# A change to a kernel

A Trainium2 kernel in Tile for eight cores. Each change is traced through the code before it is run; then its result is given, and at the end why.

## The inputs

From the reference program:

~~~python
D_MODEL = 2048
BATCH = 1
SEQ = 512
DEPTH = 1
HEAD_DIM = 64
MIX_WIDTH = D_MODEL
SWA_WIDTH = 3 * MIX_WIDTH // 8
SWA_HEADS = SWA_WIDTH // HEAD_DIM
SWA_KV_HEADS = SWA_HEADS // 3
SWA_GROUP = SWA_HEADS // SWA_KV_HEADS
WINDOW = 128
SWA_BLOCK = 128
REL_BUCKETS = 32
REL_MAX_DIST = 128
GLA_WIDTH = 3 * MIX_WIDTH // 8
GLA_HEADS = 4
GLA_DV = GLA_WIDTH // GLA_HEADS
GLA_DK = GLA_DV // 2
GLA_LOWRANK = 16
GLA_CHUNK = 64
GATE_NORMALIZER = 16.0
GATE_LOG_MIN = -1.0
SB_WIDTH = MIX_WIDTH - SWA_WIDTH - GLA_WIDTH
SB_HEADS = SB_WIDTH // HEAD_DIM
SB_BLOCK = 128
D_FF = 4 * D_MODEL
RMS_EPS = 1e-6
NEG_INF = -1e30
PROJ_SIZES = (
    SWA_WIDTH, SWA_KV_HEADS * HEAD_DIM, SWA_KV_HEADS * HEAD_DIM,
    GLA_HEADS * GLA_DK, GLA_HEADS * GLA_DK, GLA_WIDTH, GLA_WIDTH, GLA_LOWRANK,
    SB_WIDTH, SB_WIDTH, SB_WIDTH,
)
PROJ_WIDTH = sum(PROJ_SIZES)
kernel_name = 'hybrid_swa_gla_stickbreak_block'
_drawn_inputs = setup_float32
def setup_float32(seed: int = 0) -> dict:
    key = jax.random.key(0)
    ks = jax.random.split(key, 15)
    f32 = jnp.float32
    def nrm(k, shape, scale):
        return jax.random.normal(k, shape, f32) * scale
    def gain(k, shape):
        return 1.0 + 0.05 * jax.random.normal(k, shape, f32)
    return {
        'x': nrm(ks[0], (BATCH, SEQ, D_MODEL), 1.0),
        'norm_mix': gain(ks[1], (DEPTH, D_MODEL)),
        'w_in': nrm(ks[2], (DEPTH, D_MODEL, PROJ_WIDTH), D_MODEL ** -0.5),
        'swa_sinks': nrm(ks[3], (DEPTH, SWA_HEADS), 0.5),
        'rel_bias': nrm(ks[4], (REL_BUCKETS, SWA_HEADS), 0.5),
        'gla_gate_w': nrm(ks[5], (DEPTH, GLA_LOWRANK, GLA_HEADS * GLA_DK), GLA_LOWRANK ** -0.5),
        'gla_gate_b': nrm(ks[6], (DEPTH, GLA_HEADS * GLA_DK), 0.1),
        'gla_norm': gain(ks[7], (DEPTH, GLA_DV)),
        'swa_out_norm': gain(ks[8], (DEPTH, SWA_WIDTH)),
        'sb_out_norm': gain(ks[9], (DEPTH, SB_WIDTH)),
        'w_out': nrm(ks[10], (DEPTH, MIX_WIDTH, D_MODEL), MIX_WIDTH ** -0.5),
        'norm_mlp': gain(ks[11], (DEPTH, D_MODEL)),
        'w_mlp_in': nrm(ks[12], (DEPTH, D_MODEL, D_FF), D_MODEL ** -0.5),
        'w_mlp_out': nrm(ks[13], (DEPTH, D_FF, D_MODEL), D_FF ** -0.5),
        'norm_final': gain(ks[14], (D_MODEL,)),
    }
def setup_float32(seed=0):
    import zlib
    import numpy as np
    out = dict(_drawn_inputs(seed))
    spreads = {}
    factors = {'swa_sinks': 5.782,
     'gla_gate_b': 4.081,
     'gla_norm': 10.212,
     'sb_out_norm': 7.697,
     'swa_out_norm': 4.263,
     'norm_mlp': 2.99}
    for name, (base, spread) in spreads.items():
        noise = np.random.default_rng([zlib.crc32(name.encode()), seed]).standard_normal(out[name].shape)
        drawn = base * np.exp(spread * noise) if base else spread * noise
        out[name] = __import__('jax').numpy.asarray(drawn.astype(out[name].dtype))
    for name, factor in factors.items():
        out[name] = (out[name] * factor).astype(out[name].dtype)
    return out
def setup_inputs():
    return {k: jnp.asarray(v).astype(jnp.bfloat16) for k, v in setup_float32(0).items()}
~~~

## The kernel

This version passes the check below.

~~~python
import math
import contextlib
import numpy as np
import ml_dtypes
from concourse import mybir
import concourse.bass as bass
BF = mybir.dt.bfloat16
F32 = mybir.dt.float32
AF = mybir.ActivationFunctionType
OP = mybir.AluOpType
AX = mybir.AxisListType
ALLC = ("core_a", "core_b", "hbm")
GRP = ("core_a", "core_b")
NEG = -1e30
EPS = 1e-6
GROUPS = [list(range(8))]
def input_shard_spec():
    return {
        "x": (None, None, ALLC),
        "swa_sinks": (None, GRP),
        "rel_bias": (None, GRP),
        "gla_gate_w": (None, None, GRP),
        "gla_gate_b": (None, GRP),
        "gla_norm": (None, "hbm"),
        "swa_out_norm": (None, GRP),
        "sb_out_norm": (None, ALLC),
        "norm_mix": (None, ALLC),
        "w_out": (None, None, ALLC),
        "norm_mlp": (None, ALLC),
        "w_mlp_in": (None, None, ALLC),
        "w_mlp_out": (None, None, ALLC),
        "norm_final": (ALLC,),
    }
def _bucket_of_distance():
    d = np.arange(128)
    ratio = np.log(np.maximum(d, 1).astype(np.float32) / np.float32(16)) / np.float32(math.log(128 / 16))
    large = np.minimum(16 + (ratio * 16).astype(np.int32), 31)
    return np.where(d < 16, d, large)
def _constants():
    i = np.arange(128)
    ident = np.eye(128)
    flip = np.eye(128)[::-1]
    negtri = -(i[:, None] >= i[None, :]).astype(np.float64)
    zmask = np.where(i[:, None] >= i[None, :], NEG, 0.0)
    glam = ((i[:, None] // 64 == i[None, :] // 64) & (i[:, None] <= i[None, :])).astype(np.float64)
    first = np.zeros((128, 2))
    first[:, 0] = NEG
    big = np.concatenate([ident, flip, negtri, zmask, glam, first], 1)
    r = np.arange(33)[:, None]
    one = np.ones((1, 128))
    selall = np.where(r < 8, 1.0, 0.0) * one
    selg = np.where((r < 8) & (r // 2 == (i[None, :] // 16) // 2), 1.0, 0.0)
    selh0 = np.where((r < 8) & (r % 2 == 0), 1.0, 0.0) * one
    selh1 = np.where((r < 8) & (r % 2 == 1), 1.0, 0.0) * one
    onehot = np.zeros((33, 384))
    bk = _bucket_of_distance()
    for m in range(384):
        dist = 255 - m
        onehot[bk[dist] if 0 <= dist < 128 else 32, m] = 1.0
    small = np.concatenate([selall, selg, selh0, selh1, onehot], 1)
    return big.astype(ml_dtypes.bfloat16), small.astype(ml_dtypes.bfloat16)
def kernel(tc, ins, outs):
    nc = tc.nc
    big, small = _constants()
    dbig = nc.inline_tensor(big, name="consts_a")
    dsmall = nc.inline_tensor(small, name="consts_b")
    pid = nc.partition_id()
    grp = pid // 2
    hf = pid % 2
    x2 = ins["x"][0]
    win = ins["w_in"][0].rearrange("(k p) f -> p k f", p=128)
    est = contextlib.ExitStack()
    with est:
        cst = est.enter_context(tc.sbuf_pool(name="cst", bufs=1))
        ps = est.enter_context(tc.psum_pool(name="ps", bufs=1))
        early = contextlib.ExitStack()
        wk = early.enter_context(tc.sbuf_pool(name="wk", bufs=1))
        ex = early.enter_context(tc.sbuf_pool(name="ex", bufs=1))
        C = cst.tile([128, big.shape[1]], BF, name="C")
        xoc = cst.tile([128, 4, 256], BF, name="xoc")
        gmr = cst.tile([2, 128], BF, name="gmr")
        xr = x2.rearrange("(t p) f -> p t f", p=128)
        nc.scalar.dma_start(out=xoc[:], in_=xr)
        nc.scalar.dma_start(out=C[:, 0:128], in_=dbig[:, 0:128])
        wT1 = ex.tile([128, 16, 112], BF, name="wT1")
        xo = ex.tile([128, 2, 528], BF, name="xo")
        nc.sync.dma_start(out=xo[:, :, 512:528], in_=win[:, bass.ds(pid * 2, 2), 3584:3600])
        nc.scalar.dma_start(out=gmr[:], in_=ins["norm_mix"][0].rearrange("(k p) -> k p", p=128))
        ident, flip, negtri, zmask, glam = [C[:, k * 128:(k + 1) * 128] for k in range(5)]
        D = cst.tile([33, small.shape[1]], BF, name="D")
        nc.gpsimd.dma_start(out=D[:], in_=dsmall[:, :])
        selall, selg, selh0, selh1 = [D[0:8, k * 128:(k + 1) * 128] for k in range(4)]
        onehot = D[:, 512:896]
        rb = cst.tile([33, 3], BF, name="rb")
        nc.gpsimd.memset(rb[32:33, :], NEG)
        nc.gpsimd.dma_start(out=rb[0:32, :], in_=ins["rel_bias"][:, :])
        gtb = cst.tile([96, 1], F32, name="gtb")
        nc.gpsimd.dma_start(out=gtb[:], in_=ins["gla_gate_b"][0].unsqueeze(1))
        gtb = gtb[:]
        gtw = cst.tile([128, 96], BF, name="gtw")
        nc.gpsimd.dma_start(out=gtw[96:112, :], in_=ins["gla_gate_w"][0])
        ones = cst.tile([128, 128], BF, name="ones")
        nc.vector.memset(ones[:], 1.0)
        negones = cst.tile([128, 128], BF, name="negones")
        nc.vector.memset(negones[:], -1.0)
        ones32 = cst.tile([128, 128], F32, name="ones32")
        nc.vector.memset(ones32[:], 1.0)
        eps1 = cst.tile([128, 1], F32, name="eps1")
        nc.vector.memset(eps1[:], EPS)
        ident32 = cst.tile([128, 128], F32, name="ident32")
        nc.vector.tensor_copy(ident32[:], ident)
        def rsqrt(out, in_, tmp, scale, bias):
            nc.scalar.activation(tmp, in_, AF.Ln, scale=scale, bias=bias[:])
            nc.scalar.activation(out, tmp, AF.Exp, scale=-0.5)
        mSB = cst.tile([128, 4, 512], BF, name="mSB")
        mGL = cst.tile([128, 6, 512], BF, name="mGL")
        mSA = cst.tile([128, 8, 256], BF, name="mSA")
        mSC = cst.tile([64, 8, 256], BF, name="mSC")
        tSB = cst.tile([8, 512], BF, name="tSB")
        tGL = cst.tile([8, 512], BF, name="tGL")
        tSW = cst.tile([8, 256], BF, name="tSW")
        wo = ins["w_out"][0]
        woSB = cst.tile([128, 4, 256], BF, name="woSB")
        woGL = cst.tile([128, 6, 256], BF, name="woGL")
        woSA = cst.tile([128, 4, 256], BF, name="woSA")
        woSC = cst.tile([64, 4, 256], BF, name="woSC")
        w1 = cst.tile([128, 16, 1024], BF, name="w1")
        mid = cst
        def pt(tag, shape, dtype=F32):
            return ps.tile(shape, dtype, name=tag, tag=tag, bufs={"pj": 2, "tr": 2, "a": 4}[tag])
        def warm(n, after, tag):
            p = pt(tag, [128, 512])
            with tc.issue_after(after):
                for _ in range(n):
                    w = nc.tensor.matmul(p[:], lhsT=ident, rhs=xoc[:, 0:2], start=True, stop=True)
            return w.ins
        Tr = wk.tile([128, 3, 256], BF, name="Tr")
        xT = ex.tile([128, 2, 8, 528], BF, name="xT")
        sqg = ex.tile([128, 8, 4], F32, name="sqg")
        wT2 = ex.tile([128, 16, 128], BF, name="wT2")
        wPa = ex.tile([128, 16, 128], BF, name="wPa")
        wPb = ex.tile([128, 16, 160], BF, name="wPb")
        wT3 = ex.tile([128, 16, 128], BF, name="wT3")
        wT5 = ex.tile([128, 16, 128], BF, name="wT5")
        wT4 = ex.tile([128, 16, 128], BF, name="wT4")
        def ldw(dst, off, n):
            nc.sync.dma_start(out=dst, in_=win[:, :, bass.ds(off, n)])
        ldw(wT3[:, :, 0:64], pid * 64 + 3600, 64)
        ldw(wT3[:, :, 64:128], pid * 64 + 4112, 64)
        nc.scalar.preload_act_table_set("natural_log_exp_and_others")
        class Exchange:
            def __init__(self, outs_, n):
                self.cm = tc.collective(replica_groups=GROUPS, shared_outs=outs_, sems=n)
                self.cc = self.cm.__enter__()
                self.k = 0
            def send(self, outs_in):
                sem = self.cc.sems[self.k]
                self.k += 1
                inc = 0
                for o, i, kind, pat in outs_in:
                    kw_ = {kind: pat[0], "sizes": pat[1]} if isinstance(pat, tuple) else {kind: pat}
                    inc += self.cc.remote_dma_broadcast_einops(o, i, remote_sem=sem, **kw_)
                    self.last = self.cc.last_trigger.ins
                self.cc.wait_inc(sem, inc, acquire=[o for o, _, _, _ in outs_in])
            def close(self):
                self.cm.__exit__(None, None, None)
        xc = Exchange([xT[:], sqg[:]], 3)
        pp = pt("a", [128, 512], BF)
        nc.tensor.transpose(pp[:, 0:2], gmr[:], ident[0:2, 0:2])
        gmix = wk.tile([128, 2], F32, name="gmix")
        nc.vector.tensor_copy(gmix[:], pp[:, 0:2])
        ss = wk.tile([128, 4], F32, name="ss")
        sqj = wk.tile([128, 512], BF, name="sqj", tag="sq1")
        for t in range(4):
            nc.scalar.activation(sqj[:, 0:256], xoc[:, t, :], AF.Square, accum_out=ss[:, t:t + 1])
        for c in range(2):
            p = pt("tr", [128, 2, 512], BF)
            for t in range(4):
                tp = nc.tensor.transpose(p[:, 0, t * 128:(t + 1) * 128], xoc[:, t, c * 128:(c + 1) * 128], ident)
            nc.vector.tensor_scalar(xo[:, c, 0:512], p[:, 0, :], gmix[:, c:c + 1], None, OP.mult)
            xc.send([(xT[:, c], xo[:, c], "repeat", "R p f -> S p R f")])
            if c == 0:
                xc.send([(sqg[:], ss[:], "repeat", "R p f -> S p R f")])
        xsent = xc.last
        xc.close()
        scr = nc.dram_tensor("toe_scr", [3, 384], BF)
        def toeplitz():
            pb = pt("a", [128, 512])
            tm = nc.tensor.matmul(pb[0:3, 0:384], lhsT=rb[:], rhs=onehot, start=True, stop=True)
            vec = wk.tile([3, 384], BF, name="vec")
            nc.vector.tensor_copy(vec[:], pb[0:3, 0:384])
            with tc.issue_after(xsent):
                nc.gpsimd.dma_start(out=scr[:], in_=vec[:])
            nc.vector.tensor_tensor(wT1[0:1, 0, 0:1], xo[0:1, 1, 0:1], vec[0:1, 0:1], OP.add)
            return tm.ins
        with tc.issue_after(warm(6, tp.ins, "pj")):
            warm(4, toeplitz(), "pj")
        w4 = win.rearrange("p (R c) f -> p c R f", c=2)
        wT1c = wT1[:].rearrange("p (R c) f -> p c R f", c=2)
        hold = nc.sync.dma_start(out=wT1c[:, 0, :, 0:96], in_=w4[:, 0, :, bass.ds(grp * 96 + 1280, 96)])
        order = contextlib.ExitStack()
        order.enter_context(tc.issue_after(hold.ins))
        nc.sync.dma_start(out=wT1c[:, 1, :, 0:96], in_=w4[:, 1, :, bass.ds(grp * 96 + 1280, 96)])
        nc.sync.dma_start(out=C[:, 128:], in_=dbig[:, 128:])
        ldw(wT5[:, :, 0:64], grp * 192 + 128, 64)
        ldw(wT5[:, :, 64:128], grp * 64 + 768, 64)
        ldw(wT4[:], grp * 192, 128)
        ldw(wT2[:, :, 0:96], grp * 96 + 1664, 96)
        ldw(wT2[:, :, 96:128], pid * 96 + 2880, 32)
        trd = nc.sync.dma_start(out=Tr[:], in_=bass.AP(scr, 0, [[1, 128], [384, 3], [1, 256]]))
        order.close()
        order.enter_context(tc.issue_after(trd.ins))
        ldw(wPa[:, :, 0:64], pid * 64 + 4624, 64)
        ldw(wPa[:, :, 64:128], pid * 96 + 2816, 64)
        ldw(wPb[:, :, 0:96], pid * 96 + 2048, 96)
        ldw(wPb[:, :, 96:160], grp * 64 + 1024, 64)
        for j in range(4):
            nc.sync.dma_start(out=woSB[:, j, :], in_=wo[1536:2048].rearrange("(R j p) n -> j R p n", j=4, p=16)[j])
        for j in range(6):
            nc.sync.dma_start(out=woGL[:, j, :], in_=wo[768:1536].rearrange("(R j p) n -> j R p n", j=6, p=16)[j])
        wog = wo[0:768].rearrange("(g r) n -> r g n", r=192)
        nc.sync.dma_start(out=woSA[:], in_=wog[0:128])
        nc.sync.dma_start(out=woSC[:], in_=wog[128:192])
        w1r = ins["w_mlp_in"][0].rearrange("(k p) f -> p k f", p=128)
        w1c, w1rc = [t.rearrange("p (R c) f -> p c R f", c=2) for t in (w1[:], w1r)]
        def load_w1(c, R, eng=nc.sync):
            eng.dma_start(out=w1c[:, c, R:R + 2], in_=w1rc[:, c, R:R + 2])
        for c, R in ((0, 0), (0, 2), (0, 4), (0, 6), (1, 0), (1, 2)):
            load_w1(c, R)
        order.close()
        scanm = wk.tile([96, 512], BF, name="scanm")
        nc.gpsimd.memset(scanm[:], 1.0)
        nc.gpsimd.memset(scanm[:].rearrange("p (n c) -> p n c", c=64)[:, :, 0:1], 0.0)
        sst = wk.tile([128, 4], F32, name="sst")
        nc.vector.tensor_reduce(sst[:], sqg[:].rearrange("p r t -> p t r"), axis=AX.X, op=OP.add)
        prm = cst.tile([128, 12], F32, name="prm")
        gfin = cst.tile([128, 256], BF, name="gfin")
        nc.vector.tensor_copy(prm[:], sst[:, 0:1].to_broadcast([128, 12]))
        nc.vector.tensor_copy(gfin[:, 0:1], sst[:, 0:1])
        def col(at, ap, n, reps=1):
            t = prm[0:n, at:at + reps]
            nc.gpsimd.dma_start(out=t, in_=ap)
            return t
        sn2 = prm[:, 0:6]
        for i in range(2):
            col(i * 3, ins["swa_sinks"][0].unsqueeze(0).to_broadcast([128, 3]), 128, 3)
        gsb = col(6, ins["sb_out_norm"][0].unsqueeze(1), 64)
        ggl = col(7, ins["gla_norm"][0].unsqueeze(1), 96)
        gsa = col(8, ins["swa_out_norm"][0][0:128].unsqueeze(1), 128)
        gsc = col(9, ins["swa_out_norm"][0][128:192].unsqueeze(1), 64)
        gmlp = col(10, ins["norm_mlp"][0].rearrange("(k p) -> p k", p=128), 128, 2)
        nc.gpsimd.dma_start(out=gfin[:], in_=ins["norm_final"][:].unsqueeze(0).to_broadcast([128, 256]))
        rt = wk.tile([128, 4], F32, name="rt")
        rsqrt(rt[:], sst[:], sst[:], 1.0 / 2048, eps1)
        KO = [2 * R + c for c in range(2) for R in range(8)]
        pe_ = []
        def projT(w, m, rhs, n, mid_=None):
            p = pt("pj", [128, 512])
            for n_, k in enumerate(KO):
                mm_ = nc.tensor.matmul(p[0:m, 0:n], lhsT=w[:, k, 0:m], rhs=rhs(xT[:, k % 2, k // 2, 0:512]), start=(n_ == 0), stop=(n_ == 15))
                pe_[:] = [mm_.ins]
                if n_ == 7 and mid_:
                    mid_()
            return p
        def full(k):
            return k
        J = ("R (j p) f -> S (R p) j f", {"p": 16})
        ROW = "R p f -> S (R p) f"
        xc = Exchange([tGL[:], mGL[:], tSB[:], mSB[:], mSA[:], mSC[:], tSW[:]], 6)
        rB = wk.tile([128, 512], F32, name="rB")
        def token_scales():
            with tc.issue_after(pe_[0]):
                dg = wk.tile([128, 512], F32, name="dg", tag="dgenb")
                for t in range(4):
                    nc.vector.tensor_scalar(dg[:, t * 128:(t + 1) * 128], ident32[:], rt[:, t:t + 1], None, OP.mult)
                prB = pt("tr", [128, 512])
                nc.tensor.matmul(prB[:], lhsT=ones32[:], rhs=dg[:], start=True, stop=True)
                nc.vector.tensor_copy(rB[:], prB[:])
        p = projT(wT3, 128, full, 512, token_scales)
        qs = wk.tile([64, 512], BF, name="qs")
        ks = wk.tile([64, 512], BF, name="ks")
        nc.vector.scalar_tensor_tensor(qs[:], p[0:64, :], 0.125, rB[0:64], OP.mult, OP.mult)
        nc.vector.tensor_tensor(ks[:], p[64:128, :], rB[64:128], OP.mult)
        zt = [pt("a", [128, 512]) for _ in range(3)]
        zv = [zt[0][:, 0:512], zt[1][:, 0:384], zt[2][:, 0:256], zt[2][:, 256:384]]
        az = [wk.tile([128, n], F32, name=f"az{n}") for n in (512, 384, 256, 128)]
        sp = [wk.tile([128, n], BF, name=f"sp{n}") for n in (512, 384, 256, 128)]
        wz = [wk.tile([128, n], BF, name=f"wz{n}") for n in (512, 384, 256, 128)]
        for j in range(3, -1, -1):
            with (tc.issue_after(zi.ins) if j == 2 else contextlib.nullcontext()):
                zi = nc.tensor.matmul(zv[j], lhsT=ks[:, j * 128:(j + 1) * 128], rhs=qs[:, j * 128:], start=(j != 2), stop=False, skip_group_check=True)
            nc.tensor.matmul(zv[j][:, 0:128], lhsT=ident, rhs=zmask, start=False, stop=True, skip_group_check=True)
            nc.scalar.activation(az[j][:], zv[j], AF.Abs)
            nc.scalar.activation(az[j][:], az[j][:], AF.Exp, scale=-1.0)
            nc.scalar.activation(az[j][:], az[j][:], AF.Ln, bias=1.0)
            nc.vector.scalar_tensor_tensor(sp[j][:], zv[j], 0.0, az[j][:], OP.max, OP.add)
        for c in range(2):
            nc.vector.tensor_copy(wT1[:].rearrange("p (R c) f -> p c R f", c=2)[:, c, :, 96:112], xT[:, c, :, 512:528])
        with tc.issue_after(pe_[0]):
            p = projT(wT1, 112, full, 512)
        qg = wk.tile([128, 512], BF, name="qg")
        nc.vector.tensor_tensor(qg[0:112], p[0:112, :], rB[0:112], OP.mult)
        pg = pt("a", [128, 512])
        nc.tensor.matmul(pg[0:96, :], lhsT=gtw[96:112, :], rhs=qg[96:112, :], start=True, stop=True)
        ga = wk.tile([96, 512], F32, name="ga")
        nc.scalar.activation(ga[:], pg[0:96, :], AF.Abs, bias=gtb)
        gm = wk.tile([96, 512], F32, name="gm")
        nc.vector.tensor_scalar(gm[:], pg[0:96, :], gtb, 0.0, OP.add, OP.min)
        nc.scalar.activation(ga[:], ga[:], AF.Exp, scale=-1.0)
        nc.scalar.activation(ga[:], ga[:], AF.Ln, bias=1.0)
        nc.vector.tensor_tensor(gm[:], gm[:], ga[:], OP.subtract)
        nc.vector.tensor_scalar(gm[:], gm[:], 1.0 / 16.0, -1.0, OP.mult, OP.max)
        bc = ga
        nc.vector.tensor_tensor_scan(bc[:], scanm[:], gm[:], 0.0, OP.mult, OP.add)
        eb = wk.tile([96, 512], F32, name="eb")
        enb = wk.tile([96, 512], F32, name="enb", tag="dgenb")
        nc.scalar.activation(eb[:], bc[:], AF.Exp)
        nc.scalar.activation(enb[:], bc[:], AF.Exp, scale=-1.0)
        qd = wk.tile([96, 512], BF, name="qd")
        nc.vector.scalar_tensor_tensor(qd[:], qg[0:96, :], 96.0 ** -0.5, eb[:], OP.mult, OP.mult)
        for j in range(3, -1, -1):
            for i in range(3, j - 1, -1):
                nc.tensor.matmul(zv[j][:, (i - j) * 128:], lhsT=(negtri if i == j else negones[:]), rhs=sp[i][:], start=False, stop=(i == j), skip_group_check=True)
            nc.scalar.activation(wz[j][:], zv[j], AF.Exp)
        dec = wk.tile([96, 96, 7], F32, name="dec")
        nc.gpsimd.memset(dec[:, :, 0:1], 0.0)
        nc.gpsimd.tensor_copy(dec[:, :, 1:7], eb[:].rearrange("p (n c) -> p n c", c=64)[:, 1:7, 63].unsqueeze(1).to_broadcast([96, 96, 6]))
        p = projT(wT5, 128, lambda k: k[:, bass.ds(hf * 128, 384)], 384)
        rBw = rB[:, bass.ds(hf * 128, 384)]
        q2 = wk.tile([64, 384], BF, name="q2")
        nc.vector.scalar_tensor_tensor(q2[:], p[0:64, 0:384], 0.125, rBw[0:64], OP.mult, OP.mult)
        kp = wk.tile([64, 512], BF, name="kp")
        nc.vector.memset(kp[:, 0:128], 0.0)
        nc.vector.tensor_tensor(kp[:, 128:512], p[64:128, 0:384], rBw[64:128], OP.mult)
        p = projT(wT4, 128, lambda k: k[:, bass.ds(hf * 256, 256)], 256)
        rBq = rB[:, bass.ds(hf * 256, 256)]
        qA = wk.tile([64, 2, 256], BF, name="qA")
        for h in range(2):
            qa = nc.vector.scalar_tensor_tensor(qA[:, h, :], p[h * 64:(h + 1) * 64, 0:256], 0.125, rBq[h * 64:(h + 1) * 64], OP.mult, OP.mult)
        flag = wk.tile([128, 1], F32, name="flag")
        Tr0 = wk.tile([128, 3, 128], BF, name="Tr0")
        with tc.issue_after(qa.ins):
            nc.vector.tensor_copy(flag[:], C[:, bass.ds(hf + 640, 1)])
            nc.vector.tensor_scalar(Tr0[:], Tr[:, :, 0:128], flag[:], None, OP.add)
        PE_ = wk.tile([128, 6, 256], BF, name="PE_")
        pT = wk.tile([128, 6, 2, 128], BF, name="pT")
        mx = wk.tile([128, 6], F32, name="mx")
        nm = wk.tile([128, 6], F32, name="nm")
        rs = wk.tile([128, 6], F32, name="rs")
        es = wk.tile([128, 6], F32, name="es")
        for u2 in range(3):
            p = pt("a", [128, 2, 256])
            us = slice(u2 * 2, u2 * 2 + 2)
            for u in range(u2 * 2, u2 * 2 + 2):
                i, h = u // 3, u % 3
                q = q2[:, bass.ds(hf * 128 + i * 128, 128)] if h == 2 else qA[:, h, i * 128:(i + 1) * 128]
                nc.tensor.matmul(p[:, u % 2, :], lhsT=q, rhs=kp[:, bass.ds(hf * 128 + i * 128, 256)], start=True, stop=False)
                if i == 0:
                    nc.tensor.matmul(p[:, u % 2, 0:128], lhsT=flip, rhs=Tr0[:, h, :], start=False, stop=False)
                    nc.tensor.matmul(p[:, u % 2, 128:256], lhsT=flip, rhs=Tr[:, h, 128:256], start=False, stop=True)
                else:
                    nc.tensor.matmul(p[:, u % 2, :], lhsT=flip, rhs=Tr[:, h, :], start=False, stop=True)
            nc.vector.tensor_reduce(mx[:, us], p[:], axis=AX.X, op=OP.max)
            nc.vector.tensor_tensor(mx[:, us], mx[:, us], sn2[:, us], OP.max)
            nc.vector.tensor_scalar(nm[:, us], mx[:, us], -1.0, None, OP.mult)
            for u in range(u2 * 2, u2 * 2 + 2):
                nc.scalar.activation(PE_[:, u, :], p[:, u % 2, :], AF.Exp, bias=nm[:, u:u + 1], accum_out=rs[:, u:u + 1])
        nc.vector.tensor_tensor(es[:], sn2, mx[:], OP.subtract)
        nc.scalar.activation(es[:], es[:], AF.Exp)
        nc.vector.tensor_tensor(rs[:], rs[:], es[:], OP.add)
        nc.vector.reciprocal(rs[:], rs[:])
        for u in range(6):
            nc.vector.tensor_scalar(PE_[:, u, :], PE_[:, u, :], rs[:, u:u + 1], None, OP.mult)
        for u3 in range(0, 6, 3):
            p = pt("tr", [128, 6, 128], BF)
            for u in range(u3, u3 + 3):
                for kb in range(2):
                    nc.tensor.transpose(p[:, (u - u3) * 2 + kb, :], PE_[:, u, kb * 128:(kb + 1) * 128], ident)
            nc.vector.tensor_copy(pT[:, u3:u3 + 3].rearrange("p u k q -> p (u k) q"), p[:])
        p = projT(wT2, 128, full, 512)
        nc.vector.tensor_tensor(enb[:], enb[:], rB[0:96], OP.mult)
        ki = wk.tile([96, 512], BF, name="ki")
        nc.vector.tensor_tensor(ki[:], p[0:96, :], enb[:], OP.mult)
        rT = wk.tile([96, 512], F32, name="rT")
        nc.vector.tensor_tensor(rT[64:96], p[96:128, :], rB[96:128], OP.mult)
        ke = wk.tile([96, 8, 64], BF, name="ke")
        ebl = eb[:].rearrange("p (n c) -> p n c", c=64)[:, :, 63:64]
        nc.vector.tensor_tensor(ke[:], ki[:].rearrange("p (n c) -> p n c", c=64), ebl.to_broadcast([96, 8, 64]), OP.mult)
        psc = pt("a", [128, 512])
        for b in range(4):
            s = slice(b * 128, (b + 1) * 128)
            nc.tensor.matmul(psc[:, s], lhsT=ki[:, s], rhs=qd[:, s], start=True, stop=True)
        sc = wk.tile([128, 4, 128], BF, name="sc")
        nc.vector.tensor_tensor(sc[:], psc[:].rearrange("p (b q) -> p b q", b=4), glam.unsqueeze(1).to_broadcast([128, 4, 128]), OP.mult)
        pk = pt("tr", [128, 4, 128], BF)
        kef = ke[:].rearrange("p n c -> p (n c)")
        for b in range(4):
            nc.tensor.transpose(pk[:, b, 0:96], kef[:, b * 128:(b + 1) * 128], ident[0:96, 0:96])
        kT = wk.tile([128, 4, 96], BF, name="kT")
        nc.vector.tensor_copy(kT[:], pk[:, :, 0:96])
        def projP(w, n, out, dve=(1, 3)):
            for t in range(4):
                p = pt("pj", [128, 512])
                for k in range(16):
                    mm_ = nc.tensor.matmul(p[:, 0:n], lhsT=xT[:, k % 2, k // 2, t * 128:(t + 1) * 128], rhs=w[:, k, :], start=(k == 0), stop=(k == 15))
                if t in dve:
                    nc.vector.tensor_scalar(out[:, t, :], p[:, 0:n], rt[:, t:t + 1], None, OP.mult)
                else:
                    nc.scalar.activation(out[:, t, :], p[:, 0:n], AF.Copy, scale=rt[:, t:t + 1])
            return mm_.ins
        vr = wk.tile([128, 4, 128], BF, name="vr")
        projP(wPa, 128, vr)
        pk = pt("tr", [128, 4, 128], BF)
        for t in range(4):
            nc.tensor.transpose(pk[0:64, t, :], vr[:, t, 64:128], ident)
        nc.vector.tensor_copy(rT[0:64], pk[0:64].rearrange("p t q -> p (t q)"))
        se = wk.tile([96, 512], F32, name="se")
        nc.scalar.activation(se[:], rT[:], AF.Abs)
        nc.scalar.activation(se[:], se[:], AF.Exp, scale=-1.0)
        nc.scalar.activation(se[:], se[:], AF.Ln, bias=1.0)
        nc.vector.scalar_tensor_tensor(se[:], rT[:], 0.0, se[:], OP.min, OP.subtract)
        nc.scalar.activation(se[:], se[:], AF.Exp)
        srT = wk.tile([96, 512], F32, name="srT", tag="srT")
        pv = pt("a", [128, 512])
        for j in range(4):
            nc.tensor.matmul(pv[0:64, j * 128:], lhsT=vr[:, j, 0:64], rhs=wz[j][:], start=(j == 0), stop=(j == 3), skip_group_check=True)
        oSB = wk.tile([64, 512], BF, name="oSB")
        sqSB = wk.tile([64, 512], BF, name="sqSB", tag="sq1")
        nc.scalar.activation(sqSB[:], pv[0:64, :], AF.Square)
        nc.vector.tensor_scalar(oSB[:], pv[0:64, :], gsb, None, OP.mult)
        pq = pt("tr", [128, 512])
        nc.tensor.matmul(pq[0:1, :], lhsT=ones[0:64, 0:1], rhs=sqSB[:], start=True, stop=True)
        stSB = wk.tile([1, 512], BF, name="stSB")
        nc.scalar.copy(stSB[:], pq[0:1, :])
        xc.send([(tSB[:], stSB[:], "repeat", ROW)])
        xc.send([(mSB[:], oSB[:], "repeat", J)])
        vg5 = wk.tile([128, 5, 160], BF, name="vg5")
        nc.gpsimd.memset(vg5[:, 0, 96:160], 0.0)
        vg = vg5[:, 1:5, :]
        projP(wPb[:, :, 0:96], 96, vg[:, :, 0:96], range(4))
        Sb = wk.tile([96, 96, 7], BF, name="Sb")
        dS = wk.tile([96, 96, 7], F32, name="dS")
        pd = [pt("a", [128, 512]) for _ in range(2)]
        for n in range(7):
            o = (n % 2) * 64
            dst = pd[n % 2][0:96, (n // 2) * 96:(n // 2) * 96 + 96]
            nc.tensor.matmul(dst, lhsT=kT[o:o + 64, n // 2, :], rhs=vg[o:o + 64, n // 2, 0:96], start=True, stop=True)
        for b, m in ((0, 4), (1, 3)):
            (nc.vector.tensor_copy if b else nc.scalar.copy)(dS[:, :, b::2], pd[b][0:96, 0:m * 96].rearrange("p (m v) -> p v m", m=m))
        sc_ = nc.vector.tensor_tensor_scan(Sb[:].rearrange("p v n -> p (v n)"), dec[:].rearrange("p v n -> p (v n)"), dS[:].rearrange("p v n -> p (v n)"), 0.0, OP.mult, OP.add)
        pe = projP(wPb[:, :, 96:160], 64, vg[:, :, 96:160], ())
        smm = []
        def scales(mm, n, name):
            p = pt("tr", [128, 512])
            for o, sel, stat in mm:
                smm.append(nc.tensor.matmul(p[:, o], lhsT=sel, rhs=stat, start=True, stop=True).ins)
            r = mid.tile([128, 512], BF, name=f"rseg{name}")
            lnt = (wk if name == "SW" else mid).tile([128, 512], F32, name="lntw" if name == "SW" else "lnt")
            nc.scalar.activation(lnt[:], p[:], AF.Ln, scale=1.0 / n, bias=eps1[:])
            return r, lambda: nc.scalar.activation(r[:], lnt[:], AF.Exp, scale=-0.5)
        with tc.issue_after(pe):
            rSB, eSB = scales([(slice(0, 512), selall, tSB[:])], 512, "SB")
            eSB()
        vw = wk.tile([128, 3, 64], BF, name="vw")
        with tc.issue_after(sc_.ins):
            vc = nc.vector.tensor_copy(vw[:], vg5[:, bass.ds(hf * 2, 3), 96:160])
        with tc.issue_after(vc.ins):
            nc.vector.tensor_tensor(srT[:], se[:], rT[:], OP.mult)
        po = pt("a", [128, 512])
        for b in range(4):
            s = slice(b * 128, (b + 1) * 128)
            with (contextlib.nullcontext() if b else tc.issue_after(smm[-1])):
                nc.tensor.matmul(po[0:96, s], lhsT=vg[:, b, 0:96], rhs=sc[:, b, :], start=True, stop=False)
            for n in (2 * b, 2 * b + 1):
                if n > 0:
                    go = nc.tensor.matmul(po[0:96, n * 64:(n + 1) * 64], lhsT=Sb[:, :, n - 1], rhs=qd[:, n * 64:(n + 1) * 64], start=False, stop=(n % 2 == 1))
        pA = pt("a", [128, 512])
        for u in range(6):
            i, h = u // 3, u % 3
            dst = pA[0:64, 256 + i * 128:256 + (i + 1) * 128] if h == 2 else pA[h * 64:(h + 1) * 64, i * 128:(i + 1) * 128]
            for kb in range(2):
                with tc.issue_after(sa if u + kb else go.ins):
                    sa = nc.tensor.matmul(dst, lhsT=vw[:, i + kb, :], rhs=pT[:, u, kb, :], start=(kb == 0), stop=(kb == 1)).ins
        oSA = wk.tile([128, 256], BF, name="oSA")
        oSC = wk.tile([64, 256], BF, name="oSC")
        sqA = wk.tile([128, 256], BF, name="sqA")
        sqC = wk.tile([64, 256], BF, name="sqC")
        nc.vector.tensor_scalar(oSA[:], pA[:, 0:256], gsa, None, OP.mult)
        nc.vector.tensor_scalar(oSC[:], pA[0:64, 256:512], gsc, None, OP.mult)
        nc.scalar.activation(sqA[:], pA[:, 0:256], AF.Square)
        nc.scalar.activation(sqC[:], pA[0:64, 256:512], AF.Square)
        xc.send([(mSA[:], oSA[:], "repeat", "R p f -> S p R f"), (mSC[:], oSC[:], "repeat", "R p f -> S p R f")])
        oGL = wk.tile([96, 512], BF, name="oGL")
        sqGL = wk.tile([96, 512], BF, name="sqGL", tag="sq2")
        nc.scalar.activation(sqGL[:], po[0:96, :], AF.Square)
        nc.vector.scalar_tensor_tensor(oGL[:], po[0:96, :], ggl, srT[:], OP.mult, OP.mult)
        yb = [mid.tile([128, 2, 256], BF, name=f"yb{h}") for h in range(2)]
        xb = [mid.tile([128, 2, 256], BF, name=f"xb{h}") for h in range(2)]
        x1t = mid.tile([128, 4, 256], BF, name="x1t")
        pX = [[pt("a", [128, 2, 256]) for ct in range(2)] for h in range(2)]
        pG = [[pX[h][ct][:, 0] for ct in range(2)] for h in range(2)]
        pW = [[pX[1 - h][ct][:, 1] for ct in range(2)] for h in range(2)]
        pS = [pt("pj", [128, 2, 256]) for h in range(2)]
        def hv(t, h):
            return t.rearrange("p (e h q) -> p e h q", e=2, h=2)[:, :, h]
        def seg(h, dst, rhs, w, first, stop):
            n = len(rhs)
            i = None
            for ct in range(2):
                d = dst(ct).rearrange("p (e q) -> p e q", e=2)
                for j in range(n):
                    wj, r = w(j), rhs[j]
                    with (tc.issue_after(i.ins) if ct and j == 0 else contextlib.nullcontext()):
                        i = nc.tensor.matmul(d, lhsT=wj[:, ct * 128:(ct + 1) * 128], rhs=r, start=(first and j + ct == 0), stop=(stop and j == n - 1), skip_group_check=True)
            return i.ins
        mSAv = mSA[:].rearrange("p (g e) (h q) -> p g e h q", e=2, h=2)
        mSCv = mSC[:].rearrange("p (g e) (h q) -> p g e h q", e=2, h=2)
        mSBv = mSB[:].rearrange("p j (e h q) -> p j e h q", e=2, h=2)
        mGLv = mGL[:].rearrange("p j (e h q) -> p j e h q", e=2, h=2)
        def seg_sw(h, after):
            for ct in range(2):
                d = pW[h][ct].rearrange("p (e q) -> p e q", e=2)
                for n in range(8):
                    w_, m_ = ((woSA, mSAv), (woSC, mSCv))[n // 4]
                    with tc.issue_after(after):
                        after = nc.tensor.matmul(d, lhsT=w_[:, n % 4, ct * 128:(ct + 1) * 128], rhs=m_[:, n % 4, :, h, :], start=False, stop=(n == 7), skip_group_check=True).ins
            return after
        def seg_sb(h):
            return seg(h, lambda ct: pS[h][:, ct], [mSBv[:, j, :, h, :] for j in range(4)], lambda j: woSB[:, j], True, True)
        with tc.issue_after(sa):
            pe = seg_sb(0)
        with tc.issue_after(pe):
            pq = pt("tr", [128, 512])
            st = nc.tensor.matmul(pq[0:1, :], lhsT=ones[0:96, 0:1], rhs=sqGL[:], start=True, stop=True).ins
            stGL = wk.tile([1, 512], BF, name="stGL")
            nc.scalar.copy(stGL[:], pq[0:1, :])
        xc.send([(tGL[:], stGL[:], "repeat", ROW)])
        with tc.issue_after(st):
            pq = pt("tr", [128, 512])
            nc.tensor.matmul(pq[0:1, 0:256], lhsT=ones[:, 0:1], rhs=sqA[:], start=True, stop=False)
            pe = nc.tensor.matmul(pq[0:1, 0:256], lhsT=ones[0:64, 0:1], rhs=sqC[:], start=False, stop=True).ins
            stSW = wk.tile([1, 256], BF, name="stSW")
            nc.scalar.copy(stSW[:], pq[0:1, 0:256])
        xc.send([(tSW[:], stSW[:], "repeat", ROW)])
        xc.send([(mGL[:], oGL[:], "repeat", J)])
        with tc.issue_after(xc.last):
            for R in (4, 6):
                load_w1(1, R, nc.gpsimd)
        with tc.issue_after(pe):
            pe = seg_sb(1)
        xc.close()
        for h in range(2):
            for ct in range(2):
                for e in range(2):
                    with tc.issue_after(pe):
                        pe = nc.tensor.matmul(pG[h][ct][:, e * 128:(e + 1) * 128], lhsT=xoc[:, h + 2 * e, ct * 128:(ct + 1) * 128], rhs=ident,
                                              start=(e == 0), stop=False, skip_group_check=True).ins
        with tc.issue_after(pe):
            rGL, eGL = scales([(slice(0, 512), selg, tGL[:])], 192, "GL")
        with tc.issue_after(smm[-1]):
            rSW, eSW = scales([(slice(e * 256, e * 256 + 256), (selh0, selh1)[e], tSW[:]) for e in range(2)], 768, "SW")
        eGL()
        eSW()
        pe = seg_sw(0, smm[-1])
        def prescale(h, e):
            m = mGLv[:, :, e, h]
            return nc.vector.tensor_tensor(m, m, hv(rGL[:], h)[:, e].unsqueeze(1).to_broadcast([128, 6, 128]), OP.mult).ins
        early.close()
        lat = est.enter_context(tc.sbuf_pool(name="lat", bufs=1, reuse_waits="tile"))
        xg = [lat.tile([128, 2, 8, 256], BF, name=f"xg{h}", tag=f"xg{h}") for h in range(2)]
        ug = [lat.tile([128, 8, 8, 256], BF, name=f"ug{h}") for h in range(2)]
        w2 = lat.tile([128, 64, 256], BF, name="w2")
        sxg = lat.tile([128, 8, 4], F32, name="sxg")
        tmp = [lat.tile([128, 2, 256], F32, name=f"tmp{i}", tag=f"tmp{i}") for i in range(4)]
        sw32, q32 = [[tmp[2 * i + h][:] for h in range(2)] for i in range(2)]
        xc = Exchange([xg[0][:], xg[1][:], sxg[:], ug[0][:], ug[1][:]], 8)
        v = lambda t: t.rearrange("p (e q) -> p e q", e=2)
        for h in range(2):
            for ct in range(2):
                dv = nc.vector.tensor_tensor(v(q32[h][:, ct]), v(pS[h][:, ct]), hv(rSB[:], h), OP.mult).ins
        def scaled(h, ct, after):
            with tc.issue_after(after):
                return nc.vector.tensor_tensor(v(sw32[h][:, ct]), v(pW[h][ct]), hv(rSW[:], h), OP.mult).ins
        def added(h, ct, after):
            with tc.issue_after(after):
                return nc.vector.tensor_tensor(sw32[h][:, ct], sw32[h][:, ct], q32[h][:, ct], OP.add).ins
        def out(h, ct, after):
            with tc.issue_after(after):
                nc.vector.tensor_tensor(xb[h][:, ct], pG[h][ct], sw32[h][:, ct], OP.add)
            return nc.vector.tensor_scalar(yb[h][:, ct], xb[h][:, ct], gmlp[:, ct:ct + 1], None, OP.mult).ins
        def seg_gl(h, after):
            for ct in range(2):
                for e in range(2):
                    for j in range(6):
                        with tc.issue_after(after):
                            after = nc.tensor.matmul(pG[h][ct][:, e * 128:(e + 1) * 128], lhsT=woGL[:, j, ct * 128:(ct + 1) * 128], rhs=mGLv[:, j, e, h, :],
                                                     start=False, stop=(e == 1 and j == 5), skip_group_check=True).ins
            return after
        with tc.issue_after(dv):
            prescale(0, 0)
            dv = prescale(0, 1)
        pe = seg_gl(0, pe)
        dv = added(0, 0, scaled(0, 1, scaled(0, 0, dv)))
        for ct in range(2):
            dv = out(0, ct, dv if ct == 0 else added(0, 1, dv))
            xc.send([(xg[0][:, ct], yb[0][:, ct], "repeat", "R p f -> S p R f")])
        for e in range(2):
            with tc.issue_after(dv):
                dv = prescale(1, e)
        pe = seg_sw(1, pe)
        pe = seg_gl(1, pe)
        for ct in range(2):
            dv = scaled(1, ct, dv)
        for ct in range(2):
            dv = added(1, ct, dv)
        for ct in range(2):
            dv = out(1, ct, dv)
        xc.send([(xg[1][:], yb[1][:], "repeat", "R p c f -> S p c R f")])
        w2r = ins["w_mlp_out"][0].rearrange("(k p) f -> p k f", p=128)
        nc.vector.tensor_copy(w2[0:1, 0:64:8, 0:1].squeeze(2), yb[1][0:1, 1, 0:8])
        for k in range(0, 64, 8):
            nc.sync.dma_start(out=w2[:, k:k + 8], in_=w2r[:, k:k + 8])
        sx = lat.tile([128, 4], F32, name="sx")
        sqt = lat.tile([128, 256], BF, name="sqt")
        r2 = lat.tile([128, 4], F32, name="r2")
        for h in range(2):
            for f in range(8):
                p = pt("a", [128, 512])
                for n, (c, R) in enumerate((c, R) for c in range(2) for R in range(8)):
                    mm = nc.tensor.matmul(p[:, 0:256], lhsT=w1[:, 2 * R + c, f * 128:(f + 1) * 128], rhs=xg[h][:, c, R, :], start=(n == 0), stop=(n == 15))
                if f % 4 == 0:
                    u = lat.tile([128, 4, 256], BF, name="u", bufs=2)
                rl = lat.tile([128, 512], F32, name="rl", tag=f"tmp{2 + f % 2}")[:, 0:256]
                nc.scalar.activation(rl, p[:, 0:256], AF.Relu)
                nc.vector.tensor_tensor(u[:, f % 4, :], rl, p[:, 0:256], OP.mult)
                if h == 1 and f < 4:
                    p = pt("tr", [128, 512], BF)
                    with tc.issue_after(mm.ins):
                        for ct in range(2):
                            nc.tensor.transpose(p[:, ct * 128:(ct + 1) * 128], xb[f // 2][:, ct, (f % 2) * 128:(f % 2 + 1) * 128], ident)
                    nc.scalar.copy(x1t[:, f, :], p[:, 0:256])
                    nc.scalar.activation(sqt[:], x1t[:, f, :], AF.Square, accum_out=sx[:, f:f + 1])
                if h == 1 and f == 4:
                    xc.send([(sxg[:], sx[:], "repeat", "R p f -> S p R f")])
                    nc.vector.tensor_reduce(r2[:], sxg[:].rearrange("p r t -> p t r"), axis=AX.X, op=OP.add)
                    nc.vector.tensor_scalar(r2[:], r2[:], 1.0 / 2048, EPS, OP.mult, OP.add)
                    nc.vector.reciprocal(r2[:], r2[:])
                if f % 4 == 3:
                    xc.send([(ug[h][:, :, f - 3:f + 1, :], u[:], "repeat", "R p c f -> S p R c f")])
        outv = outs[0][0].rearrange("(t p) f -> t p f", p=128)
        so = lat.tile([128, 4], F32, name="so")
        fo = [lat.tile([128, 256], BF, name="fo", bufs=2) for t in range(4)]
        o32 = [lat.tile([128, 512], F32, name="o32", tag=f"tmp{t % 2}") for t in range(4)]
        sog = [lat.tile([128, 8, 1], F32, name=f"sog{t}") for t in range(4)]
        rf = lat.tile([128, 4], F32, name="rf")
        fg = [lat.tile([128, 2, 8, 256], BF, name=f"fg{h}", tag=f"xg{h}") for h in range(2)]
        xc.close()
        xc = Exchange([fg[0][:], fg[1][:]] + [x[:] for x in sog], 8)
        def final(t, after=()):
            h, t2 = t // 2, t % 2
            nc.vector.tensor_reduce(rf[:, t:t + 1], sog[t][:].rearrange("p r o -> p (r o)"), axis=AX.X, op=OP.add)
            rsqrt(rf[:, t:t + 1], rf[:, t:t + 1], rf[:, t:t + 1], 1.0 / 2048, eps1)
            dfl = fg[h][:, t2].rearrange("p r f -> p (r f)")
            with contextlib.ExitStack() as order:
                for i in after:
                    order.enter_context(tc.issue_after(i))
                if t == 3:
                    a = nc.vector.tensor_scalar(dfl[:, 0:1024], dfl[:, 0:1024], rf[:, t:t + 1], None, OP.mult)
                    nc.sync.dma_start(out=outv[h + 2 * t2, :, 0:1024], in_=dfl[:, 0:1024])
                    with tc.issue_after(a.ins):
                        a = nc.vector.tensor_scalar(dfl[:, 1024:1664], dfl[:, 1024:1664], rf[:, t:t + 1], None, OP.mult)
                else:
                    a = nc.vector.tensor_scalar(dfl[:, 0:1664], dfl[:, 0:1664], rf[:, t:t + 1], None, OP.mult)
                b = nc.scalar.activation(dfl[:, 1664:], dfl[:, 1664:], AF.Copy, scale=rf[:, t:t + 1])
            lo = 1024 if t == 3 else 0
            nc.sync.dma_start(out=outv[h + 2 * t2, :, lo:], in_=dfl[:, lo:])
            return a.ins, b.ins
        for t in range(4):
            h, t2 = t // 2, t % 2
            p = pt("a", [128, 512])
            ks_ = [(R, f) for q in range(2) for R in range(8) for f in range(q * 4, q * 4 + 4)]
            for n, (R, f) in enumerate(ks_):
                nc.tensor.matmul(p[:, 0:256], lhsT=ug[h][:, R, f, t2 * 128:(t2 + 1) * 128], rhs=w2[:, R * 8 + f, :], start=(n == 0), stop=(n == 63))
            with contextlib.ExitStack() as order:
                if t in (1, 2):
                    for i in final(t - 1):
                        order.enter_context(tc.issue_after(i))
                if t == 3:
                    order.enter_context(tc.issue_after(fl.ins))
                nc.vector.scalar_tensor_tensor(o32[t][:, 0:256], p[:, 0:256], r2[:, t:t + 1], x1t[:, t, :], OP.mult, OP.add)
                q = nc.scalar.activation(sqt[:], o32[t][:, 0:256], AF.Square, accum_out=so[:, t:t + 1])
            fl = nc.vector.tensor_tensor(fo[t][:], o32[t][:, 0:256], gfin[:], OP.mult)
            if t == 3:
                final(2, [fl.ins, q.ins])
            dst = fg[h][:, t2]
            xc.send([(sog[t][:], so[:, t:t + 1], "repeat", "R p f -> S p R f")])
            xc.send([(dst, fo[t][:], "repeat", "R p f -> S p R f")])
        final(3)
        xc.close()
~~~

## The check

Each version is built for the chip and then run in the instruction-level simulator with its race detector on. The run must end, and the outputs must be finite and agree with the reference within bounds. A version can fail by a data race, a semaphore race, a deadlock, NaN or inf, wrong values, a read of memory that it has not written, or a refusal by the build. The simulator fills memory that was never written with NaN and refuses most reads of bytes that still belong to an earlier tile. Tile gives a tile its slot at its first write; tiles of one tag take their slots in the order in which the code first writes them, while other ready work may be reordered; a deadlock over slots is found when the kernel is built.

## Change 1, to the kernel above

~~~diff
--- before.py
+++ after.py
@@ -115,7 +115,7 @@
         mSB = cst.tile([128, 4, 512], BF, name="mSB")
         mGL = cst.tile([128, 6, 512], BF, name="mGL")
         mSA = cst.tile([128, 8, 256], BF, name="mSA")
-        mSC = cst.tile([64, 8, 256], BF, name="mSC")
+        mSC = cst.tile([128, 8, 256], BF, name="mSC")
         tSB = cst.tile([8, 512], BF, name="tSB")
         tGL = cst.tile([8, 512], BF, name="tGL")
         tSW = cst.tile([8, 256], BF, name="tSW")
@@ -123,7 +123,7 @@
         woSB = cst.tile([128, 4, 256], BF, name="woSB")
         woGL = cst.tile([128, 6, 256], BF, name="woGL")
         woSA = cst.tile([128, 4, 256], BF, name="woSA")
-        woSC = cst.tile([64, 4, 256], BF, name="woSC")
+        woSC = cst.tile([128, 2, 256], BF, name="woSC")
         w1 = cst.tile([128, 16, 1024], BF, name="w1")
         mid = cst
         def pt(tag, shape, dtype=F32):
@@ -220,7 +220,8 @@
             nc.sync.dma_start(out=woGL[:, j, :], in_=wo[768:1536].rearrange("(R j p) n -> j R p n", j=6, p=16)[j])
         wog = wo[0:768].rearrange("(g r) n -> r g n", r=192)
         nc.sync.dma_start(out=woSA[:], in_=wog[0:128])
-        nc.sync.dma_start(out=woSC[:], in_=wog[128:192])
+        for b in range(2):
+            nc.sync.dma_start(out=woSC[b * 64:(b + 1) * 64], in_=wog[128:192, b::2])
         w1r = ins["w_mlp_in"][0].rearrange("(k p) f -> p k f", p=128)
         w1c, w1rc = [t.rearrange("p (R c) f -> p c R f", c=2) for t in (w1[:], w1r)]
         def load_w1(c, R, eng=nc.sync):
@@ -266,7 +267,7 @@
             return k
         J = ("R (j p) f -> S (R p) j f", {"p": 16})
         ROW = "R p f -> S (R p) f"
-        xc = Exchange([tGL[:], mGL[:], tSB[:], mSB[:], mSA[:], mSC[:], tSW[:]], 6)
+        xc = Exchange([tGL[:], mGL[:], tSB[:], mSB[:], mSA[:], mSC[0:64], tSW[:]], 6)
         rB = wk.tile([128, 512], F32, name="rB")
         def token_scales():
             with tc.issue_after(pe_[0]):
@@ -489,7 +490,7 @@
         nc.vector.tensor_scalar(oSC[:], pA[0:64, 256:512], gsc, None, OP.mult)
         nc.scalar.activation(sqA[:], pA[:, 0:256], AF.Square)
         nc.scalar.activation(sqC[:], pA[0:64, 256:512], AF.Square)
-        xc.send([(mSA[:], oSA[:], "repeat", "R p f -> S p R f"), (mSC[:], oSC[:], "repeat", "R p f -> S p R f")])
+        xc.send([(mSA[:], oSA[:], "repeat", "R p f -> S p R f"), (mSC[0:64], oSC[:], "repeat", "R p f -> S p R f")])
         oGL = wk.tile([96, 512], BF, name="oGL")
         sqGL = wk.tile([96, 512], BF, name="sqGL", tag="sq2")
         nc.scalar.activation(sqGL[:], po[0:96, :], AF.Square)
@@ -517,13 +518,12 @@
         mSCv = mSC[:].rearrange("p (g e) (h q) -> p g e h q", e=2, h=2)
         mSBv = mSB[:].rearrange("p j (e h q) -> p j e h q", e=2, h=2)
         mGLv = mGL[:].rearrange("p j (e h q) -> p j e h q", e=2, h=2)
-        def seg_sw(h, after):
-            for ct in range(2):
-                d = pW[h][ct].rearrange("p (e q) -> p e q", e=2)
-                for n in range(8):
-                    w_, m_ = ((woSA, mSAv), (woSC, mSCv))[n // 4]
-                    with tc.issue_after(after):
-                        after = nc.tensor.matmul(d, lhsT=w_[:, n % 4, ct * 128:(ct + 1) * 128], rhs=m_[:, n % 4, :, h, :], start=False, stop=(n == 7), skip_group_check=True).ins
+        def seg_sw(h, ct, after):
+            d = pW[h][ct].rearrange("p (e q) -> p e q", e=2)
+            for n in range(6):
+                w_, m_ = (woSA[:, n], mSAv[:, n]) if n < 4 else (woSC[:, n - 4], mSCv[:, 2 * (n - 4)])
+                with tc.issue_after(after):
+                    after = nc.tensor.matmul(d, lhsT=w_[:, ct * 128:(ct + 1) * 128], rhs=m_[:, :, h, :], start=False, stop=(n == 5), skip_group_check=True).ins
             return after
         def seg_sb(h):
             return seg(h, lambda ct: pS[h][:, ct], [mSBv[:, j, :, h, :] for j in range(4)], lambda j: woSB[:, j], True, True)
@@ -561,10 +561,12 @@
             rSW, eSW = scales([(slice(e * 256, e * 256 + 256), (selh0, selh1)[e], tSW[:]) for e in range(2)], 768, "SW")
         eGL()
         eSW()
-        pe = seg_sw(0, smm[-1])
-        def prescale(h, e):
+        pe = smm[-1]
+        for h, ct in ((0, 0), (0, 1), (1, 1)):
+            pe = seg_sw(h, ct, pe)
+        def prescale(h, e, eng=nc.vector):
             m = mGLv[:, :, e, h]
-            return nc.vector.tensor_tensor(m, m, hv(rGL[:], h)[:, e].unsqueeze(1).to_broadcast([128, 6, 128]), OP.mult).ins
+            return eng.tensor_tensor(m, m, hv(rGL[:], h)[:, e].unsqueeze(1).to_broadcast([128, 6, 128]), OP.mult).ins
         early.close()
         lat = est.enter_context(tc.sbuf_pool(name="lat", bufs=1, reuse_waits="tile"))
         xg = [lat.tile([128, 2, 8, 256], BF, name=f"xg{h}", tag=f"xg{h}") for h in range(2)]
@@ -589,25 +591,27 @@
                 nc.vector.tensor_tensor(xb[h][:, ct], pG[h][ct], sw32[h][:, ct], OP.add)
             return nc.vector.tensor_scalar(yb[h][:, ct], xb[h][:, ct], gmlp[:, ct:ct + 1], None, OP.mult).ins
         def seg_gl(h, after):
-            for ct in range(2):
-                for e in range(2):
+            for k in range(4):
+                    ct, e = (k // 2, k % 2) if h == 0 else (k % 2, k // 2)
                     for j in range(6):
                         with tc.issue_after(after):
                             after = nc.tensor.matmul(pG[h][ct][:, e * 128:(e + 1) * 128], lhsT=woGL[:, j, ct * 128:(ct + 1) * 128], rhs=mGLv[:, j, e, h, :],
                                                      start=False, stop=(e == 1 and j == 5), skip_group_check=True).ins
             return after
         with tc.issue_after(dv):
+            dv = nc.vector.tensor_copy(mSC[64:128].rearrange("p (g e) q -> p g e q", e=2)[:, 0::2], mSC[0:64].rearrange("p (g e) q -> p g e q", e=2)[:, 1::2]).ins
+        with tc.issue_after(dv):
             prescale(0, 0)
             dv = prescale(0, 1)
+        prescale(1, 0, nc.gpsimd)
         pe = seg_gl(0, pe)
         dv = added(0, 0, scaled(0, 1, scaled(0, 0, dv)))
         for ct in range(2):
             dv = out(0, ct, dv if ct == 0 else added(0, 1, dv))
             xc.send([(xg[0][:, ct], yb[0][:, ct], "repeat", "R p f -> S p R f")])
-        for e in range(2):
-            with tc.issue_after(dv):
-                dv = prescale(1, e)
-        pe = seg_sw(1, pe)
+        with tc.issue_after(dv):
+            dv = prescale(1, 1)
+        pe = seg_sw(1, 0, pe)
         pe = seg_gl(1, pe)
         for ct in range(2):
             dv = scaled(1, ct, dv)
~~~

### Trace

1. Hunks in order.
   - `mSC` grows from 64 to 128 partitions with the same row of 8 × 256 bf16.
   - `woSC` becomes `[128, 2, 256]` instead of `[64, 4, 256]`.
   - The `woSC` load becomes two DMAs, `b` = 0 and 1, over `wog[128:192, b::2]`.
   - `shared_outs` and the send name `mSC[0:64]`.
   - `seg_sw` takes `ct` and runs 6 matmuls. The last two use all 128 partitions of `woSC` and `mSC`.
   - The first call site traces `seg_sw` for (0,0), (0,1), (1,1). `prescale` takes an engine.
   - `seg_gl` reorders its (ct, e) loops for h = 1.
   - A vector copy `mSC[64:128] <- mSC[0:64]` is added. `prescale(1, 0)` moves to GpSimd. Only (1,0) of `seg_sw` stays at the later site.

2. Space. A tile of 64 partitions already reserves its bytes on all 128 partitions, so `mSC` costs 8·256·2 = 4096 bytes per partition before and after. `woSC` falls from 2048 to 1024 bytes. The total shrinks, so space closes.

3. Weight load. For b = 0, `wog[128:192, 0::2]` gives groups 0 and 2, landing in `woSC[0:64]`. For b = 1, groups 1 and 3 land in `woSC[64:128]`. Source and destination are both `[64, 2, 256]`. So `woSC[0:64, m]` is group 2m and `woSC[64:128, m]` is group 2m+1. All 128 partitions are written before any read of `woSC`.

4. Is the folding right once the copy has run? `mSC` is indexed by R = 2g + e. The copy's destination `[:, 0::2]` takes g = 0, 2 and its source `[:, 1::2]` takes g = 1, 3. After it, `mSC[64:128]` at g = 0 holds group 1, and at g = 2 holds group 3. `seg_sw` at n = 4 pairs `woSC[:, 0]` with `mSCv[:, 0]` (groups 0 and 1). At n = 5 it pairs `woSC[:, 1]` with `mSCv[:, 2]` (groups 2 and 3). The algebra matches the four old K = 64 matmuls.

5. Is the exchange still consistent? The send names `(mSC[0:64], oSC[:], ...)`, with `oSC` of 64 partitions, and `shared_outs` names the same range. The receive therefore writes partitions 0 to 63 only. `self.cc.wait_inc(sem, inc, acquire=...)` acquires exactly that range. The send count stays 6 (tSB, mSB, mSA with mSC, tGL, tSW, mGL), equal to the 6 semaphores. The exchange closes, and it leaves partitions 64 to 127 unwritten.

6. Who writes `mSC[64:128]` before its first read? The first call site reads:
   `for h, ct in ((0, 0), (0, 1), (1, 1)):`
   `pe = seg_sw(h, ct, pe)`
   In the first trip, h = 0, ct = 0, n = 0..3 read `woSA` and `mSAv`, both full. At n = 4 the stationary operand is `woSC[:, 0]` and the moving operand is `mSCv[:, 0][:, :, 0, :]`, from `mSCv = mSC[:].rearrange(...)`. It spans partitions 0 to 127, e = 0..1 and q = 0..127. At n = 5 it is group 2, likewise.
   The only writer of `mSC[64:128]` is the `nc.vector.tensor_copy(mSC[64:128]...` line. That line comes after `early.close()`, after the `lat` tiles, after the next `Exchange` and after the `q32` loop. There is no memset of `mSC`, and no other DMA or send names its upper half.

7. Could the copy still run before these matmuls? Tile derives dependencies from the access history in the order in which the code traces instructions. When the matmul at n = 4 is traced, the history of `mSC` holds only the receive into `[0:64]`, so it gets no dependency on a later write. When the copy is traced, it finds earlier readers of `mSC[64:128]`, so it becomes a write after read and waits for those matmuls. `issue_after(dv)` adds only an edge to a vector instruction. The order is therefore matmuls first, copy second, on every schedule. Three calls × two matmuls = six matmuls read the unwritten half: (0,0), (0,1) and (1,1), each at n = 4 and n = 5.

8. What do those bytes hold? `mSC` lives in `cst`, opened first with `bufs=1` and kept to the end. Its tag is its own name, so no earlier tile shared its slot. The bytes were never written, and the simulator fills such memory with NaN. Partitions 64 to 127 of `woSC` hold real weights, so nothing masks the contraction rows. The sums over K = 128 in `pW[0][0]`, `pW[0][1]` and `pW[1][1]` would be NaN. These feed `scaled`, `added`, `out`, then `xb` and `yb`.

9. Does the ordering form a cycle instead? The copy waits on the matmuls of step 6. Those wait on `smm[-1]`, the receives, the weights and the earlier `pX` writes, none of which waits on the copy. `prescale(0, 0)` follows the copy, `seg_gl(0, pe)` follows it, and `seg_sw(1, 0, pe)` is traced after the copy and reads valid data. No cycle appears.

10. PSUM for the early `seg_sw(1, 1)`. `pW[1][1]` is `pX[0][1][:, 1]`. The `pG` residual matmuls run first, with `start=(e == 0)` on each of the four banks. As the Trainium skill's PSUM page states, a first-flag matmul clears the has-written bits of the whole 2 KiB bank on the 32-partition quadrants it writes, here all four. The `start=False` writes to the other half then overwrite on first touch and accumulate afterwards. No later start hits these banks before evacuation. Closed.

11. `seg_gl` for h = 1: k = 0..3 gives (ct, e) = (0,0), (1,0), (0,1), (1,1). All four column halves receive their 6 matmuls, each with `start=False`, and each bank's stop falls at e = 1, j = 5. Closed.

12. `prescale(1, 0, nc.gpsimd)` reads `mGL` and `rGL`, both in SBUF, and writes `mGL`. The Trainium skill's GPSIMD page forbids PSUM, and no operand is PSUM. The slice e = 0, h = 1 is disjoint from those the vector scales, and Tile tracks its read in `seg_gl(1)`. The copy has one SBUF input, so it cannot be the first instruction of VectorE's two-input quadrant hang.

13. Weighing. Layout, weights, exchange, PSUM flags and engine legality hold. The fault is in trace order: six matmuls take 128 partitions of `mSC` while only 64 have a writer, and the copy that fills the rest is traced later and held behind them. This is certain on every schedule. The event met first is the read of never-written memory. NaN in the sums is its consequence and the nearest alternative description. The forecast is failure by a read of unwritten bytes at the n = 4 matmul of `seg_sw(0, 0)`.

Verdict before the run: it reads memory that it has not written, or goes out of bounds (chance of passing: 3 in 100).

### Result

The version read memory that it had not written, or went out of bounds.

~~~text
concourse.bass_interp.WorkerFailure: Worker process crashed during simulation: 1 (exit code 1), 4 (exit code 1), 5 (exit code 1), 6 (exit code 1), 7 (exit code 1), 8 (exit code 1)
Worker 1 raised RuntimeError: Attempt to read data for sbuf tensor mSC_144 (id: 23) accessed memory that's partially uninitialized
(The other workers' errors are in this exception's `raised`, and on stderr.)
~~~

## Trying a fix

Steps 6 to 8 found it: the refused read of `mSC_144`, id 23, "partially uninitialized", fits the first `woSC` matmul reading `mSC[64:128]` before its copy. The repair must trace that copy after `xc.close()` but before the first `seg_sw`, so Tile makes the matmuls wait.

~~~diff
--- before.py
+++ after.py
@@ -562,4 +562,5 @@
         eGL()
         eSW()
+        nc.vector.tensor_copy(mSC[64:128].rearrange("p (g e) q -> p g e q", e=2)[:, 0::2], mSC[0:64].rearrange("p (g e) q -> p g e q", e=2)[:, 1::2])
         pe = smm[-1]
         for h, ct in ((0, 0), (0, 1), (1, 1)):
@@ -599,6 +600,4 @@
                                                      start=False, stop=(e == 1 and j == 5), skip_group_check=True).ins
             return after
-        with tc.issue_after(dv):
-            dv = nc.vector.tensor_copy(mSC[64:128].rearrange("p (g e) q -> p g e q", e=2)[:, 0::2], mSC[0:64].rearrange("p (g e) q -> p g e q", e=2)[:, 1::2]).ins
         with tc.issue_after(dv):
             prescale(0, 0)
~~~

The copy now waits for the receive into `mSC[0:64]`, and all eight `woSC` matmuls wait for the copy. Groups 0 and 2 of the upper half are filled, the only ones read. Tile counts, space and the 6 sends stay. The copy loses its queue edge after the `q32` products, but no peer's `mSC` send needs a later vector result, so no cycle appears. The GpSimd `prescale` and early `seg_sw(1, 1)` have not been run and carry the remaining risk. Chance of passing: 88 in 100.

The patched version passed the check.

The run confirms that with the copy traced before the three early `seg_sw` calls the version passes, GpSimd `prescale` included; the patched version was not run on a chip. The patch cures the fault and keeps the whole folding. It gives up the copy's issue edge behind the `q32` products and the edge that held `prescale(0, 0)` and `prescale(0, 1)` behind the copy. The copy need not be traced after `xc.close()`, as the try says: the announced count of the `mSC` send makes every later read of `mSC[0:64]` wait, just as `seg_sb(0)` reads `mSB` before the close. What the fix needs is a place after that send and before the first `seg_sw`. Moving the three calls below the copy at its old place would mend the same order. Both hunks were tested together.

## Why change 1 failed

Tile records dependencies in the order in which the code traces instructions, so a writer traced after a reader is held behind it and cannot supply it. That rule decides the case; the ban on reading unwritten memory comes from the check. Before the change the `woSC` matmuls took 64 partitions of `mSC`, exactly those that the broadcast filled.

The result on a chip would be wrong too (inferred, not run): six matmuls would multiply real weights in `woSC[64:128]` by leftover SBUF contents and add the products into `pW`.

The trace in hindsight. The forecast was right, by the right cause. Steps 6 and 7 decided it and hold. The message confirms the tensor and the partial initialization; it leaves the exact matmul unnamed. Step 8's NaN sums were not reached, because the read itself was refused.

The patched version keeps the same folding, exchange and `seg_gl` order, and its pass in the simulator bears out steps 4, 5 and 11. It also keeps the early `seg_sw(1, 1)` of step 10 and the GpSimd `prescale` of step 12. It does not test step 9, since the order of the copy and the three calls is what it changes.

To carry over. When a change fills the second half of a tile by an on-chip copy so that matmuls can use all 128 partitions, check that the copy is traced before every matmul that reads that half; under Tile a copy traced later waits for those reads rather than feeding them.
